# A change to a kernel

A Trainium2 kernel in Tile for eight cores. Each change is traced through the code before it is run; then its result is given, and at the end why.

## The inputs

From the reference program:

~~~python
D_MODEL = 1024
BATCH = 1
SEQ = 1024
DEPTH = 1
DEC_BATCH = 1
DEC_SEQ = 1024
PAST_LEN = 128
ATT_HEADS = 8
HEAD_DIM = 64
ATT_WIDTH = ATT_HEADS * HEAD_DIM
SSM_WIDTH = D_MODEL - ATT_WIDTH
SSM_GROUP_CH = 16
SSM_GROUPS = SSM_WIDTH // SSM_GROUP_CH
SSM_STATE = 64
MIX_WIDTH = ATT_WIDTH + SSM_WIDTH
IN_COLS = 3 * ATT_WIDTH + SSM_WIDTH
D_FF = 4 * D_MODEL
PLE_DIM = 256
NUM_BUCKETS = 32
REL_MAX_DISTANCE = 1024
DIL_WINDOWS = (128, 512, 2048)
DIL_RATES = (1, 4, 16)
DT_MIN = 0.001
DT_MAX = 0.1
RMS_EPS = 1e-6
NEG_INF = -1e30
kernel_name = 'hybrid_s5_dilated_attention_encoder'
_first_inputs = setup_float32
_narrow_inputs = setup_float32
~~~

The reference program's inputs, by name, type and shape, before any split over the cores:

~~~text
x_prompt: bfloat16 [1, 1024, 1024]
x_sample: bfloat16 [1, 1024, 1024]
p_prompt: bfloat16 [1, 1, 1024, 256]
p_sample: bfloat16 [1, 1, 1024, 256]
rel_bias: bfloat16 [32, 8]
g_mix: bfloat16 [1, 1024]
w_in: bfloat16 [1, 1024, 2048]
ssm_a_re: bfloat16 [1, 2, 32, 64]
ssm_a_im: bfloat16 [1, 2, 32, 64]
ssm_log_dt: bfloat16 [1, 2, 32]
ssm_b_re: bfloat16 [1, 2, 32, 64, 16]
ssm_b_im: bfloat16 [1, 2, 32, 64, 16]
ssm_c_re: bfloat16 [1, 2, 32, 16, 64]
ssm_c_im: bfloat16 [1, 2, 32, 16, 64]
ssm_d: bfloat16 [1, 32, 16]
w_glu: bfloat16 [1, 512, 512]
b_glu: bfloat16 [1, 512]
g_att_out: bfloat16 [1, 512]
g_ssm_out: bfloat16 [1, 512]
w_out: bfloat16 [1, 1024, 1024]
g_mlp: bfloat16 [1, 1024]
w_mlp1: bfloat16 [1, 1024, 4096]
w_mlp2: bfloat16 [1, 4096, 1024]
g_ple: bfloat16 [1, 1024]
w_ple_gate: bfloat16 [1, 1024, 1024]
w_ple_proj: bfloat16 [1, 256, 1024]
g_final: bfloat16 [1024]
~~~

## The kernel

This version passes the check below. Parts that the changes do not touch are left out, as marked.

~~~python
import math
import numpy as np
import ml_dtypes
from concourse import bass, mybir
BF = mybir.dt.bfloat16
F32 = mybir.dt.float32
ACTF = mybir.ActivationFunctionType
ALU = mybir.AluOpType
AX = mybir.AxisListType
NEG = -30000.0
EPS = 1e-6
TWO_PI = 6.283185
J4 = ("core_b", "hbm")
LS = 896
def input_shard_spec():
    return {
        "rel_bias": (None, J4),
        "ssm_a_re": (None, None, J4, None),
        "ssm_a_im": (None, None, J4, None),
        "ssm_log_dt": (None, None, J4),
        "ssm_b_re": (None, None, J4, None, None),
        "ssm_b_im": (None, None, J4, None, None),
        "ssm_c_re": (None, None, J4, None, None),
        "ssm_c_im": (None, None, J4, None, None),
        "ssm_d": (None, J4, None),
    }
def _bucket(delta):
    n = -delta
    ret = np.where(n < 0, 16, 0)
    n = np.abs(n)
    nf = np.maximum(n, 1).astype(np.float32)
    large = 8 + (np.log(nf / np.float32(8)) / np.float32(math.log(128.0)) * np.float32(8)).astype(np.int32)
    large = np.minimum(large, 15)
    return ret + np.where(n < 8, n, large)
def _bias_tables():
    dls, stats = [], []
    for sgn in (1, -1):
        dl = sgn * (np.arange(384) - 191)
        dls.append(dl)
        stats.append(np.where(np.abs(dl) <= 64, 0.0, NEG))
        dl = sgn * 4 * (np.arange(512) - 255)
        mult = (np.abs(dl) <= 256).astype(np.float64) + (dl % 16 == 0)
        dls.append(dl)
        stats.append(np.where(mult > 0, np.log(np.maximum(mult, 1.0)), NEG))
    dl = np.concatenate(dls)
    st = np.concatenate(stats).astype(np.float32)
    oh = (np.arange(32)[:, None] == _bucket(dl)[None, :]).astype(np.float32)
    return oh, np.stack([st, st])
def kernel(tc, ins, outs):
    nc = tc.nc
    bf16 = ml_dtypes.bfloat16
    groups = [list(range(8))]
    pid = nc.partition_id()
    jj = pid % 4
    cb = np.zeros((128, 128 * 3 + 32 + 1), np.float32)
    cb[:, 0:128] = np.eye(128)
# ... lines 57 to 68 left out
    LT = oh.shape[1]
# ... lines 70 to 73 left out
    d_vec = nc.dram_tensor("bias_vec", [2, LT], BF)
    from contextlib import ExitStack
    es = ExitStack()
    pool = es.enter_context(tc.sbuf_pool(name="main", bufs=1))
    psum = es.enter_context(tc.psum_pool(name="ps", bufs=5))
    def sb(name, shape, dt, off):
        return pool.tile(shape, dt, name=name, offset=off)
    def ps(name, shape=(128, 512), dt=F32):
        return psum.tile(list(shape), dt, name=name, tag="ps")
    def ps2(name):
        return psum.tile([128, 512], F32, name=name, tag="ps2", bufs=3)
    K = 1024
    w1 = [None] * 8
    wo = sb("wo", [128, 8, 1024], BF, 64 * K)
    wp = sb("wp", [128, 2, 1024], BF, 96 * K)
    wgl = sb("wgl", [128, 4, 512], BF, 100 * K)
# ... lines 90 to 92 left out
    small = 105 * K + 512
    xown = sb("xown", [128, 2, 1024], BF, 107 * K)
    rec_g = sb("rec_g", [128, 8, 128], BF, 111 * K)
    rec_a = sb("rec_a", [128, 8, 128], BF, 113 * K)
    AB = 115 * K
# ... lines 98 to 130 left out
    SC = 48 * K
# ... lines 132 to 137 left out
    SP = mybir.EngineType.SP
    spo = tc.manual_schedule(engines={SP})
    spo.__enter__()
    xin2 = [sb(f"xin{q}", [128, 2, 1024], BF, 24 * K + q * 4 * K) for q in range(4)]
    nc.sync.dma_start(out=c_b[:], in_=d_cb[:, :])
    for q in range(4):
        nc.sync.dma_start(out=xin2[q][:], in_=xpc[:, 2 * q:2 * q + 2, :], cond=(pid < 4))
    for q in (0, 1, -1, 3, 2):
        if q < 0:
            for u in range(4):
                nc.sync.dma_start(out=xin2[u][:], in_=xqc[:, 2 * u:2 * u + 2, :], cond=(pid >= 4))
            continue
        nc.sync.dma_start(out=wi[:, :, q * 128:(q + 1) * 128], in_=wiv[:, :, bass.ds(jj * 128 + q * 512, 128)])
    so = [small]
    def sm(name, shape, dt):
        n = 1
        for s in shape[1:]:
            n *= s
        b = n * (2 if dt == BF else 4)
        b = (b + 31) // 32 * 32
        t = sb(name, shape, dt, so[0])
        so[0] += b
        assert so[0] <= 107 * K
        return t
    po = [80 * K]
    def pr(name, shape, dt):
        n = 1
        for s in shape[1:]:
            n *= s
        b = n * (2 if dt == BF else 4)
        b = (b + 31) // 32 * 32
        t = sb(name, shape, dt, po[0])
        po[0] += b
        assert po[0] <= 94 * K, po[0]
        return t
    c_f = pr("c_f", [128, 328], F32)
    kvt = c_f[:, 0:72]
# ... lines 175 to 205 left out
    nc.gpsimd.memset(ceps[:], EPS)
    def rstd(dst, ss, scale, eps):
        nc.gpsimd.tensor_scalar(out=dst, in0=ss, scalar1=scale, scalar2=eps, op0=ALU.mult, op1=ALU.add)
        nc.gpsimd.tensor_tensor(out=dst, in0=dst, in1=cneg[:], op=ALU.pow)
    def load_w1(ks, eng=None):
        w1v = ins["w_mlp1"][0].rearrange("(k p) n -> p k n", p=128)
        for k in ks:
            w1[k] = sb(f"w1_{k}", [128, 4096], BF, 8 * K * k)
            (eng or nc.sync).dma_start(out=w1[k][:], in_=w1v[:, k, :])
    EN = mybir.EngineType
    mix = tc.manual_schedule(engines={EN.PE, EN.DVE, EN.Activation, EN.Pool})
    mix.__enter__()
    MAGIC = 12582912.0
    sl = [slice(0, 512), slice(512, 1024)]
    def tt(o_, a, b, op):
        nc.vector.tensor_tensor(out=o_, in0=a, in1=b, op=op)
    def frac(x, tmp, wr):
        nc.vector.tensor_scalar(out=tmp, in0=x, scalar1=MAGIC, scalar2=MAGIC, op0=ALU.add, op1=ALU.subtract)
        nc.vector.tensor_tensor(out=wr, in0=x, in1=tmp, op=ALU.subtract)
    halfpi = pr("halfpi", [128, 1], F32)
# ... lines 226 to 235 left out
    def xt(t):
        return xin2[t // 2][:, t % 2, :]
    def sq(t):
        jk = pool.tile([128, 1024], BF, name="jk", offset=junk_off)
        if t in (3, 5):
            nc.vector.tensor_tensor_reduce(out=jk[:], in0=xt(t), in1=xt(t), scale=1.0, scalar=0.0, op0=ALU.mult,
                                           op1=ALU.add, accum_out=ssx[:, t:t + 1])
        else:
            nc.scalar.activation(out=jk[:], in_=xt(t), func=ACTF.Square, accum_out=ssx[:, t:t + 1])
        rstd(rsx[:, t:t + 1], ssx[:, t:t + 1], 1.0 / 1024, EPS)
    def xs(t):
        xsl[t] = pool.tile([128, 1024], BF, name="xs", offset=xsc_off, bufs=2)
        nc.vector.tensor_scalar(out=xsl[t][:], in0=xt(t), scalar1=rsx[:, t:t + 1], scalar2=None, op0=ALU.mult)
        pxl[t] = ps("px", (128, 8, 128), BF)
        for k in range(8):
            nc.tensor.transpose(pxl[t][:, k, :], xsl[t][:, k * 128:(k + 1) * 128], ident)
    def ev(t, act):
        (nc.scalar.copy if act else nc.vector.tensor_copy)(xT[:, :, t * 128:(t + 1) * 128], pxl[t][:])
    dtc = pr("dtc", [8, 2], F32)
    pa = pr("pa", [8, 4, 128], F32)
# ... lines 256 to 304 left out
        for i, P in enumerate((Pre, Pim)):
# ... lines 306 to 326 left out
    def biasvec():
        for c0 in range(0, LT, 512):
            n = min(512, LT - c0)
            pb = ps("pb")
            nc.tensor.matmul(pb[0:2, 0:n], lhsT=rb[:], rhs=oht[:, c0:c0 + n], start=True, stop=True)
            nc.vector.tensor_tensor(out=bvec[:, c0:c0 + n], in0=pb[0:2, 0:n], in1=stt[:, c0:c0 + n], op=ALU.add)
    gmx = sm("gmx", [128, 8], F32)
    def gains():
        pg = ps("pg", (128, 1024), BF)
        nc.tensor.transpose(pg[:, 0:8], growm[:], ident[0:8, 0:8])
        nc.vector.tensor_copy(gmx[:], pg[:, 0:8])
    def wfold(ks):
        for k in ks:
            nc.vector.tensor_scalar(out=wi[:, k, :], in0=wi[:, k, :], scalar1=gmx[:, k:k + 1], scalar2=None, op0=ALU.mult)
# ... lines 341 to 378 left out
    def hankel(h, off, dims):
        base = d_vec[h, off:off + 1]
        return bass.AP(base.tensor, base.offset, dims)
    for h in range(2):
        for s, dst in ((0, brev), (1, biasT)):
# ... lines 384 to 400 left out
    load_w1((0, 1, 2))
    def zmm(q, hf, nat=False):
        pz = ps("pz")
        for k in range(8):
# ... lines 405 to 421 left out
    def drain(*gs):
        for g in gs:
            for _ in g:
                pass
# ... lines 426 to 434 left out
        def Pb(P):
            return P[:, d * 4:(d + 1) * 4, sx].rearrange("p q s -> p s q").unsqueeze(3).to_broadcast([128, 8, 4, 16])
        def Bb(i):
            return bb[:, i, d * 4:(d + 1) * 4, :].unsqueeze(1).to_broadcast([128, 8, 4, 16])
# ... lines 439 to 469 left out
        def Pc(P):
            return P[:, d * 4:(d + 1) * 4, :].unsqueeze(3).to_broadcast([128, 4, 9, 16])
        def Cc(ri):
            return Csb[:, d * 2 + ri].unsqueeze(2).to_broadcast([128, 4, 9, 16])
        tv = [ca_t[d][:, i, :].rearrange("p (q s h) -> p q s h", q=4, s=9) for i in range(4)]
        for i, (P, ri) in enumerate(((Pre, 0), (Pim, 1), (Pim, 0), (Pre, 1))):
            nc.gpsimd.tensor_tensor(out=tv[i], in0=Pc(P), in1=Cc(ri), op=ALU.mult)
    def CA(d):
        tv = [ca_t[d][:, i, :].rearrange("p (q s h) -> p q s h", q=4, s=9) for i in range(4)]
        for g in range(2):
            r = slice(64 * g, 64 * g + 64)
            tt(CAbd[r, d, 0, :, :, g, :], tv[0][r], tv[1][r], ALU.subtract)
            nc.vector.scalar_tensor_tensor(
                out=CAbd[r, d, 1, :, :, g, :].rearrange("p q s h -> p (q s) h"),
                in0=tv[2][r].rearrange("p q s h -> p (q s) h"), scalar=-1.0,
                in1=tv[3][r].rearrange("p q s h -> p (q s) h"), op0=ALU.mult, op1=ALU.subtract)
    BAT = sb("BAT", [128, 2, 2, 8, 128], BF, SC)
    Bp0 = pr("Bp0", [128, 2, 2, 128], BF)
    def bat(d):
        nc.gpsimd.tensor_copy(Bp0[:, d], BAbd[:, d, :, 0 if d == 0 else 7].rearrange("p r a b c -> p r (a b c)"))
        for ri in range(2):
            pt = ps("pt", (128, 8, 128), BF)
            for s in range(8):
                nc.tensor.transpose(pt[:, s, :], BAbd[:, d, ri, s].rearrange("p a b c -> p (a b c)"), ident)
                if s % 2:
                    yield
            nc.scalar.copy(BAT[:, d, ri], pt[:])
    sinT = sb("sinT", [128, 8, 128], BF, sin_off)
    cosT = sb("cosT", [128, 8, 128], BF, 94 * K)
    nc.scalar.activation(out=sinT[:], in_=e_f[:], func=ACTF.Sin, scale=TWO_PI)
    nc.scalar.activation(out=e_f[:], in_=e_f[:], func=ACTF.Abs)
    nc.scalar.activation(out=cosT[:], in_=e_f[:], func=ACTF.Sin, scale=-TWO_PI, bias=halfpi[:])
    Xsb = sb("Xsb", [128, 2, 8, 128], BF, xsb_off)
    def chunk():
        psx = [ps(f"psx{p}") for p in range(4)]
        for d in range(2):
            for ri in range(2):
                c0 = (d * 2 + ri) * 128
                for t in range(8):
                    for p in range(4):
                        rr = slice(32 * p, 32 * p + 32)
                        nc.tensor.matmul(psx[p][:, c0:c0 + 128], lhsT=BAT[rr, d, ri, 7 - t, :],
                                         rhs=uT[rr, t * 128:(t + 1) * 128], start=(t == 0), stop=(t == 7),
                                         tile_position=(32 * p, 0))
        CA(0)
        for p in range(4):
            v = psx[p][:].rearrange("p (a b) -> p a b", a=4)
            cp = nc.scalar.copy if p < 2 else nc.vector.tensor_copy
            cp(Xsb[:, :, p, :], v[:, 0:2, :])
            cp(Xsb[:, :, 4 + p, :], v[:, 2:4, 127::-1])
        CA(1)
    def cls(t, r, a=None):
        v = t.rearrange("p (m r) -> p r m", r=4)[:, r, :]
        return v if a is None else v[:, a * 128:(a + 1) * 128]
    def win(i):
        return max(0, 128 * i - 64), min(1024, 128 * i + 192)
    UN = [(0, 0), (0, 7)] + [(0, i) for i in range(1, 7)] + [(1, i) for i in range(8)]
    R1 = sb("R1", [65, 1024], BF, xin_off + 5 * K)
    def wid(u):
        return 192 if u in ((0, 0), (0, 7)) else 256
    def spair(h, n):
        Q, Kt = (qA, kA) if h == 0 else (qB, kB)
        mc = 64 if h == 0 else 0
        pS = ps2("pS")
        for e in range(2):
            kd, i = UN[2 * n + e]
            w = wid((kd, i))
            if kd == 0:
                w0, w1_ = win(i)
                nc.tensor.matmul(pS[:, 256 * e:256 * e + w], lhsT=Q[:, 128 * i:128 * i + 128], rhs=Kt[:, w0:w1_],
                                 start=True, stop=True)
            else:
                nc.tensor.matmul(pS[:, 256 * e:256 * e + w], lhsT=cls(Q[:], i // 2, i % 2), rhs=cls(Kt[:], i // 2),
                                 start=True, stop=True)
        for e in range(2):
            kd, i = UN[2 * n + e]
            w = wid((kd, i))
            a0 = (win(i)[0] - (128 * i - 64)) if kd == 0 else 384 - 128 * (i % 2)
            js = pool.tile([128, 256], BF, name="js", offset=junk_off, bufs=2)
            nc.vector.tensor_tensor_reduce(out=js[:, 0:w], in0=pS[:, 256 * e:256 * e + w], in1=biasS[:, h, a0:a0 + w],
                                           scale=1.0, scalar=-1e30, op0=ALU.add, op1=ALU.max,
                                           accum_out=mst[:, 8 * kd + i, mc:mc + 1])
    def rows(h):
        Q = qA if h == 0 else qB
        ms, pr_ = (slice(0, 65), slice(64, 65)) if h == 0 else (slice(0, 1), slice(0, 1))
        pr4s = []
        for b in range(2):
            pr1 = ps("pr1")
            for i in range(4):
                nc.tensor.matmul(pr1[ms, i * 128:i * 128 + 128], lhsT=mst[:, 4 * b + i, ms], rhs=nident, start=True, stop=True)
            nc.scalar.copy(R1[pr_, sl[b]], pr1[pr_, :])
        for b in range(2):
            pr4 = ps("pr4")
            pr4s.append(pr4)
            for i in range(4):
                nc.tensor.matmul(pr4[ms, i * 128:i * 128 + 128], lhsT=mst[:, 8 + 4 * b + i, ms], rhs=nident, start=True, stop=True)
        for b in range(2):
            tt(Q[pr_, :].rearrange("p (m r) -> p r m", r=4)[:, 2 * b:2 * b + 2],
# ... lines 568 to 574 left out
    def vlay():
        for V in (V1, V2):
            pv = ps("pv", (128, 8, 128), BF)
            for i in range(8):
                src = vT[:, i * 128:(i + 1) * 128] if V is V1 else cls(vT[:], i // 2, i % 2)
                nc.tensor.transpose(pv[:, i, :], src, ident)
                if i % 4 == 3:
                    yield
            nc.vector.tensor_copy(V[:, :, 0, 0:64], pv[:, :, 0:64])
            nc.scalar.copy(V[:, :, 1, 64:128], pv[:, :, 64:128])
    dumm = sm("dumm", [128, 1], F32)
    def preload(f):
        nc.scalar.activation(out=dumm[:], in_=ceps[:], func=f)
    def take(g, n):
        for _ in range(n):
            if next(g, None) is None and False:
                break
    def chain(*gs):
        for g in gs:
            yield from g
    fill = chain(bat(0), bat(1), zmm(3, 0), zmm(3, 1), zmm(2, 0, True), zmm(2, 1, True), vlay())
    for n in range(8):
        spair(0, n)
# ... lines 598 to 603 left out
    drain(fill)
    preload(ACTF.Exp)
    chunk()
    PT_off = AB + 10 * K
    pocp = sb("pocp", [128, 2, 512], F32, AB)
    rD = sb("rD", [128, 1024], F32, AB + 14 * K)
    pO = {}
    def tpair(h, n):
        Q, Kt = (qA, kA) if h == 0 else (qB, kB)
        pT = ps2("pT")
        for e in range(2):
            kd, i = UN[2 * n + e]
            w = wid((kd, i))
            o_ = pT[:, 256 * e:256 * e + w]
            if kd == 0:
                w0, w1_ = win(i)
                a0 = w0 - (128 * i - 64)
                nc.tensor.matmul(o_, lhsT=Kt[:, 128 * i:128 * i + 128], rhs=Q[:, w0:w1_], start=True, stop=False)
            else:
                a0 = 384 - 128 * (i % 2)
                nc.tensor.matmul(o_, lhsT=cls(Kt[:], i // 2, i % 2), rhs=cls(Q[:], i // 2), start=True, stop=False)
            nc.tensor.matmul(o_, lhsT=jrev, rhs=biasT[:, h, a0:a0 + w], start=False, stop=True)
        w = wid(UN[2 * n])
        PT = pool.tile([128, 2, 256], BF, name="PT", offset=PT_off, bufs=4)
        nc.scalar.activation(out=PT[:, :, 0:w], in_=pT[:].rearrange("p (e c) -> p e c", e=2)[:, :, 0:w], func=ACTF.Exp)
        return PT
    def opair(h, n, PT):
        po_ = pO[h]
        for e in range(2):
            kd, i = UN[2 * n + e]
            w = wid((kd, i))
            if kd == 1:
                r = i // 2
                oc = (r % 2) * 256
                nc.tensor.matmul(po_[r // 2][:, oc:oc + 256], lhsT=V2[:, i, h, :], rhs=PT[:, e, :],
                                 start=(i % 4 == 0), stop=False, skip_group_check=True)
            else:
                w0, w1_ = win(i)
                pv_ = PT[:, e, 0:w].rearrange("p (m r) -> p r m", r=4)
                for b in range(2):
                    nc.tensor.matmul(po_[b][:].rearrange("p (r m) -> p r m", r=2)[:, :, w0 // 4:w1_ // 4],
                                     lhsT=V1[:, i, h, :], rhs=pv_[:, 2 * b:2 * b + 2], start=False, stop=(i == 7 and n == 0),
                                     skip_group_check=True)
    ORD = [4, 5, 6, 7, 1, 2, 3, 0]
    def att(h, at=-1, hook=None):
        pO[h] = [ps(f"po{h}{b}") for b in range(2)]
        prev = []
        for q_, n in enumerate(ORD):
            if q_ == at:
                hook()
            prev.append((n, tpair(h, n)))
            if len(prev) > 2:
                opair(h, *prev.pop(0))
        for x_ in prev:
            opair(h, *x_)
    pkt = {}
    def mk_pk():
        pk = pkt[0] = ps("pk")
        for p in range(4):
            for d in range(2):
                i0 = 0 if d == 0 else 1
                for ri in range(2):
                    nc.tensor.matmul(pk[32 * p:32 * p + 32, d * 256:(d + 1) * 256],
                                     lhsT=Bp0[:, d, ri, 32 * p:32 * p + 32],
                                     rhs=CAbd[:, d, ri, p, i0:i0 + 8].rearrange("p s a b -> p (s a b)"),
                                     start=(ri == 0), stop=(ri == 1), tile_position=(0, 32 * p))
    att(0, 5, mk_pk)
    for b in range(2):
        nc.scalar.copy(pocp[:, b, :], pO[0][b][:])
    lam = sb("lam", [128, 8, 128], F32, lam_off)
    nc.gpsimd.tensor_copy(lam[:], lam8[:].unsqueeze(2).to_broadcast([128, 8, 128]))
# ... lines 675 to 688 left out
    def lamscan(ri):
        nc.vector.tensor_tensor_scan(out=Gt[:, ri, :], data0=lamf, data1=Zt[:, ri, :], initial=0.0,
                                     op0=ALU.mult, op1=ALU.add)
    tt(r1[:], X0, cf_, ALU.mult)
    tt(r2[:], X1, sf_, ALU.mult)
    tt(Zt[:, 0, :], r1[:], r2[:], ALU.add)
    lamscan(0)
    nc.vector.tensor_copy(dcolf[:], dcol[:])
# ... lines 697 to 699 left out
    pkv = pkt[0][:].rearrange("p (d s q) -> p d s q", d=2, s=8)
    tt(dg[:], dg[:], pkv[:, 0, 0, :], ALU.add)
    tt(KTc[:, 7, :], dg[:], pkv[:, 1, 7, :], ALU.add)
    nc.vector.tensor_copy(KTc[:, 8:15, :], pkv[:, 0, 1:8, :])
    nc.vector.tensor_copy(KTc[:, 0:7, :], pkv[:, 1, 0:7, :])
    for p in range(4):
        r = slice(32 * p, 32 * p + 32)
        nc.gpsimd.tensor_copy(KTbd[r, :, 32 * p:32 * p + 32], KTc[r])
    H = Xsb
    nc.gpsimd.memset(H[:, :, 0:4, 0:1], 0.0)
    nc.gpsimd.memset(H[:, :, 4:8, 127:128], 0.0)
    tt(Zt[:, 1, :], r3[:], r4[:], ALU.subtract)
    lamscan(1)
    def v8(x):
        return x.rearrange("p (a b) -> p a b", a=8)
    for ri in range(2):
        a_, b_ = (r1, r2) if ri == 0 else (r3, r4)
        tt(a_[:], Gt[:, 0, :], cf_ if ri == 0 else sf_, ALU.mult)
        tt(b_[:], Gt[:, 1, :], sf_ if ri == 0 else cf_, ALU.mult)
        op = ALU.subtract if ri == 0 else ALU.add
        tt(H[:, ri, 0:4, 1:128], v8(a_[:])[:, 0:4, 0:127], v8(b_[:])[:, 0:4, 0:127], op)
        tt(H[:, ri, 4:8, 126::-1], v8(a_[:])[:, 4:8, 0:127], v8(b_[:])[:, 4:8, 0:127], op)
    pg2 = ps("pg2", (128, 1024), BF)
    nc.tensor.transpose(pg2[:, 0:28], grow[:], ident[0:28, 0:28])
    nc.vector.tensor_copy(gcol[:, 8:36], pg2[:, 0:28])
    nc.vector.tensor_scalar(out=bgh[:], in0=gcol[:, 32:36], scalar1=0.5, scalar2=None, op0=ALU.mult)
    att(1)
    preload(ACTF.Gelu_apprx_tanh)
    py = [ps(f"py{i}") for i in range(2)]
    for b in range(2):
        for n, dl in enumerate([0] + [x for x in range(-7, 8) if x != 0]):
            lo = max(4 * b, dl, 0)
            hi = min(4 * b + 4, 8 + dl, 8)
            if lo >= hi:
                continue
            nc.tensor.matmul(py[b][:, (lo - 4 * b) * 128:(hi - 4 * b) * 128], lhsT=KTbd[:, 7 + dl, :],
                             rhs=uT[:, (lo - dl) * 128:(hi - dl) * 128], start=(n == 0), stop=False,
                             skip_group_check=True)
    for t in range(8):
        for d in range(2):
            idx = t + 1 if d == 0 else t
            for ri in range(2):
                for p in range(4):
                    nc.tensor.matmul(py[t // 4][32 * p:32 * p + 32, (t % 4) * 128:(t % 4) * 128 + 128],
                                     lhsT=CAbd[:, d, ri, p, idx].rearrange("p a b -> p (a b)"),
                                     rhs=H[:, ri, d * 4 + p, :], start=False, stop=(d == 1 and ri == 1),
                                     tile_position=(0, 32 * p), skip_group_check=True)
    def nat(x, b):
        return x.rearrange("p (th tm c) -> p tm th c", th=2, tm=4)[:, 2 * b:2 * b + 2]
    def rmv(x):
        return x.rearrange("p (tm c th) -> p tm th c", tm=2, th=2)
    hs = [(slice(0, 64), slice(64, 128)), (slice(64, 128), slice(0, 64))]
    src = [[pocp[:, 0, :], pocp[:, 1, :]], [pO[1][0][:], pO[1][1][:]]]
    asend = sb("asend", [128, 8, 128], BF, asend_off)
    av = asend[:].rearrange("p t c -> p (t c)")
    for h in range(2):
        nr, dr = hs[h]
        for b in range(2):
            nc.vector.reciprocal(nat(rD[nr, :], b), rmv(src[h][b][dr, :]))
        for b in range(2):
            tt(nat(av[nr, :], b), rmv(src[h][b][nr, :]), nat(rD[nr, :], b), ALU.mult)
    gsend = sb("gsend", [128, 8, 128], BF, gsend_off)
    for b in range(2):
        nc.scalar.activation(out=gsend[:].rearrange("p t c -> p (t c)")[:, sl[b]], in_=py[b][:], func=ACTF.Gelu_apprx_tanh)
    pT_ = sb("pT_", [128, 2, 2, 128], BF, 80 * K)
    ppl = sb("ppl", [128, 2, 1024], BF, AB + 83 * K)
    pq = psum.tile([128, 4, 128], BF, name="pq", tag="ps2", bufs=3)
    for s in range(2):
        for k in range(2):
            nc.tensor.transpose(pq[:, s * 2 + k, :], pown[:, s, k * 128:(k + 1) * 128], ident)
    nc.scalar.copy(pT_[:].rearrange("p a b c -> p (a b) c"), pq[:])
    for s in range(2):
        for c in range(2):
            pp2 = ps2("pp2")
            for k in range(2):
                nc.tensor.matmul(pp2[:], lhsT=pT_[:, s, k, :], rhs=wp[:, k, c * 512:(c + 1) * 512], start=(k == 0), stop=(k == 1))
            nc.scalar.mul(ppl[:, s, sl[c]], pp2[:], 0.5)
    load_w1((5, 6, 4, 3))
    with tc.collective(replica_groups=groups, shared_outs=[rec_a[:], rec_g[:]], sems=2) as cc:
        s0, s1 = cc.sems
        i0 = cc.remote_dma_broadcast_einops(rec_a[:], asend[:], remote_sem=s0, rearrange="R P S F -> S P R F")
        i1 = cc.remote_dma_broadcast_einops(rec_g[:], gsend[:], remote_sem=s1, rearrange="R P S F -> S P R F")
        cc.wait_inc(s0, i0, acquire=[rec_a[:]])
        cc.wait_inc(s1, i1, acquire=[rec_g[:]])
    load_w1((7,), nc.gpsimd)
    w2 = sb("w2", [128, 32, 1024], BF, AB)
    w2v = ins["w_mlp2"][0].rearrange("(k p) n -> p k n", p=128)
    for i in range(8):
        nc.gpsimd.dma_start(out=w2[:, i * 4:(i + 1) * 4, :], in_=w2v[:, i * 4:(i + 1) * 4, :])
    wg = sb("wg", [128, 8, 1024], BF, 80 * K)
    wgv = ins["w_ple_gate"][0].rearrange("(k p) n -> p k n", p=128)
    o = AB + 64 * K
    hres = sb("hres", [128, 2, 1024], F32, o); o += 8 * K
    sT = sb("sT", [128, 4, 256], BF, o); o += 2 * K
    th_off = o; o += 1 * K
    fT = sb("fT", [128, 8, 256], BF, o); o += 4 * K
    hbf = sb("hbf", [128, 2, 1024], BF, o); o += 4 * K
    o += 4 * K
    gfin = sb("gfin", [128, 1024], BF, o); o += 2 * K
    sqa = sb("sqa", [128, 8, 128], BF, 98 * K)
    rl_off = AB + 72 * K
    assert o <= 212800, o
    hT = sb("hT", [128, 32, 256], BF, 64 * K)
    gat = [sb(f"gat{i}", [128, 8, 1024], BF, 16 * K * i) for i in range(2)]
    nc.sync.dma_start(out=gfin[:], in_=ins["g_final"].rearrange("(o d) -> o d", o=1).to_broadcast([128, 1024]))
    for k in range(8):
        nc.vector.tensor_scalar(out=wo[:, k, :], in0=wo[:, k, :], scalar1=gcol[:, 24 + k:25 + k], scalar2=None, op0=ALU.mult)
    rm = sm("rm", [128, 2], F32)
    rm2 = sm("rm2", [128, 2], F32)
    rp = sm("rp", [128, 2], F32)
    rf = sm("rf", [128, 2], F32)
    sse = sm("sse", [128, 16], F32)
    rr4 = sm("rr4", [128, 4], F32)
    rgv = rec_g[:].rearrange("p (s j) c -> p j s c", s=2)
    tt(sqa[:], rec_a[:], rec_a[:], ALU.mult)
    pss = ps("pss")
    for s in range(2):
        for k in range(4):
            nc.tensor.matmul(pss[:, s:s + 1], lhsT=sqa[:, 4 * s + k, :], rhs=ones, start=(k == 0), stop=(k == 3))
    for m in range(4):
        pgl = ps2("pgl")
        for k in range(4):
            nc.tensor.matmul(pgl[:, 0:256].rearrange("p (s c) -> p s c", s=2), lhsT=wgl[:, k, m * 128:(m + 1) * 128],
                             rhs=rgv[:, k], start=(k == 0), stop=(k == 3))
        th = pool.tile([128, 256], BF, name="th", offset=th_off, bufs=2)
        nc.scalar.activation(out=th[:], in_=pgl[:, 0:256], func=ACTF.Tanh, scale=0.5, bias=bgh[:, m:m + 1])
        nc.vector.scalar_tensor_tensor(out=sT[:, m, :].rearrange("p (s c) -> p s c", s=2),
                                       in0=th[:].rearrange("p (s c) -> p s c", s=2), scalar=1.0,
                                       in1=rgv[:, m], op0=ALU.add, op1=ALU.mult)
    sqs = sb("sqs", [128, 4, 256], BF, 96 * K)
    tt(sqs[:], sT[:], sT[:], ALU.mult)
    pat_ = {}
    def watt(s):
        for c in range(2):
            pat_[s, c] = ps("pa_")
            for k in range(4):
                nc.tensor.matmul(pat_[s, c][:], lhsT=rec_a[:, 4 * s + k, :], rhs=wo[:, k, c * 512:(c + 1) * 512], start=(k == 0), stop=(k == 3))
    watt(0)
    for s in range(2):
        for k in range(4):
            nc.tensor.matmul(pss[:, 2 + s:3 + s], lhsT=sqs[:, k, s * 128:(s + 1) * 128], rhs=ones, start=(k == 0), stop=(k == 3))
    nc.vector.tensor_scalar(out=rr4[:, 0:2], in0=pss[:, 0:2], scalar1=1.0 / 512, scalar2=EPS, op0=ALU.mult, op1=ALU.add)
    nc.vector.tensor_scalar(out=rr4[:, 2:4], in0=pss[:, 2:4], scalar1=1.0 / 512, scalar2=4 * EPS, op0=ALU.mult, op1=ALU.add)
    nc.gpsimd.tensor_tensor(out=rr4[:], in0=rr4[:], in1=cneg[:].to_broadcast([128, 4]), op=ALU.pow)
    watt(1)
    def att_ev(s):
        for c in range(2):
            nc.vector.scalar_tensor_tensor(out=hres[:, s, sl[c]], in0=pat_[s, c][:], scalar=rr4[:, s:s + 1], in1=xown[:, s, sl[c]],
                                           op0=ALU.mult, op1=ALU.add)
    def halves(s, c, gc, dst, q):
        nc.scalar.copy(hbf[:, s, sl[c]], hres[:, s, sl[c]])
        def tr():
            ph = ps("ph", (128, 4, 128), BF)
            for k in range(4):
                nc.tensor.transpose(ph[:, k, :], hbf[:, s, (4 * c + k) * 128:(4 * c + k + 1) * 128], ident)
            g = gcol[:, gc + 4 * c:gc + 4 * c + 4].unsqueeze(2).to_broadcast([128, 4, 128])
            tt(dst[:, 4 * c:4 * c + 4, s * 128:(s + 1) * 128], ph[:], g, ALU.mult)
            sqr(s, c, q)
        return tr
    def sqr(s, c, q):
        jk = pool.tile([128, 512], BF, name="jk2", offset=AB + 73 * K)
        nc.scalar.activation(out=jk[:], in_=hres[:, s, sl[c]], func=ACTF.Square, accum_out=sse[:, q + 2 * s + c:q + 2 * s + c + 1])
    def rms(dst, s, q):
        nc.gpsimd.tensor_tensor(out=dst, in0=sse[:, q + 2 * s:q + 2 * s + 1], in1=sse[:, q + 2 * s + 1:q + 2 * s + 2], op=ALU.add)
        rstd(dst, dst, 1.0 / 1024, EPS)
    att_ev(0)
    pend = []
    for s in range(2):
        for c in range(2):
            pb_ = ps2("pb_")
            for k in range(4):
                nc.tensor.matmul(pb_[:], lhsT=sT[:, k, s * 128:(s + 1) * 128], rhs=wo[:, 4 + k, c * 512:(c + 1) * 512], start=(k == 0), stop=(k == 3))
            nc.vector.scalar_tensor_tensor(out=hres[:, s, sl[c]], in0=pb_[:], scalar=rr4[:, 2 + s:3 + s], in1=hres[:, s, sl[c]],
                                           op0=ALU.mult, op1=ALU.add)
            pend.append(halves(s, c, 8, fT, 0))
            if len(pend) > 1:
                pend.pop(0)()
        if s == 0:
            att_ev(1)
    pend.pop(0)()
    for s in range(2):
        rms(rm[:, s:s + 1], s, 0)
        nc.gpsimd.tensor_tensor(out=rm2[:, s:s + 1], in0=rm[:, s:s + 1], in1=rm[:, s:s + 1], op=ALU.mult)
    for i in range(2):
        nc.gpsimd.dma_start(out=wg[:, i * 4:(i + 1) * 4, :], in_=wgv[:, i * 4:(i + 1) * 4, :])
    for m in range(16):
        pm = ps("pm")
        for u in range(2):
            for k in range(8):
                nc.tensor.matmul(pm[:, u * 256:(u + 1) * 256], lhsT=w1[k][:, (2 * m + u) * 128:(2 * m + u + 1) * 128],
                                 rhs=fT[:, k, :], start=(k == 0), stop=(k == 7))
        rl = pool.tile([128, 512], BF, name="rl", offset=rl_off, bufs=2)
        nc.scalar.activation(out=rl[:], in_=pm[:], func=ACTF.Relu)
        tt(hT[:, 2 * m:2 * m + 2, :].rearrange("p a b -> p (a b)"), rl[:], rl[:], ALU.mult)
    eT = sb("eT", [128, 8, 256], BF, AB + 75 * K)
    obf = sb("obf", [128, 2, 1024], BF, 48 * K)
    pend = []
    def mlp2(s, c):
        p2 = ps("p2")
        for k in range(32):
            nc.tensor.matmul(p2[:], lhsT=hT[:, k, s * 128:(s + 1) * 128], rhs=w2[:, k, c * 512:(c + 1) * 512],
                             start=(k == 0), stop=(k == 31))
            if k == 9 and pend:
                pend.pop(0)()
        nc.vector.scalar_tensor_tensor(out=hres[:, s, sl[c]], in0=p2[:], scalar=rm2[:, s:s + 1], in1=hres[:, s, sl[c]],
                                       op0=ALU.mult, op1=ALU.add)
        pend.append(halves(s, c, 16, eT, 4))
    def rpl(s):
        rms(rp[:, s:s + 1], s, 4)
        nc.gpsimd.tensor_scalar(out=rp[:, s:s + 1], in0=rp[:, s:s + 1], scalar1=0.5, scalar2=None, op0=ALU.mult)
    pes = {}
    def gmm(s, c, ks):
        if ks[0] == 0:
            pes[s, c] = ps2("pe_")
        for k in ks:
            nc.tensor.matmul(pes[s, c][:], lhsT=eT[:, k, s * 128:(s + 1) * 128], rhs=wg[:, k, c * 512:(c + 1) * 512],
                             start=(k == 0), stop=(k == 7))
    def gev(s, c):
        tg = pool.tile([128, 512], BF, name="tg", offset=rl_off, bufs=2)
        nc.scalar.activation(out=tg[:], in_=pes[s, c][:], func=ACTF.Tanh, scale=rp[:, s:s + 1])
        tg2 = pool.tile([128, 512], BF, name="tg2", offset=AB + 74 * K)
        nc.vector.scalar_tensor_tensor(out=tg2[:], in0=tg[:], scalar=1.0, in1=ppl[:, s, sl[c]], op0=ALU.add, op1=ALU.mult)
        tt(hres[:, s, sl[c]], hres[:, s, sl[c]], tg2[:], ALU.add)
        sqr(s, c, 8)
    def final(s):
        rms(rf[:, s:s + 1], s, 8)
        for c in range(2):
            nc.vector.scalar_tensor_tensor(out=obf[:, s, sl[c]], in0=hres[:, s, sl[c]], scalar=rf[:, s:s + 1], in1=gfin[:, sl[c]], op0=ALU.mult, op1=ALU.mult)
    lo4, hi4 = (0, 1, 2, 3), (4, 5, 6, 7)
    with tc.collective(replica_groups=groups, shared_outs=[gat[0][:], gat[1][:]], sems=2) as cc:
        s0, s1 = cc.sems
        mlp2(0, 0)
        mlp2(0, 1)
        mlp2(1, 0)
        rpl(0)
        for c in range(2):
            gmm(0, c, lo4 + hi4)
            gev(0, c)
        final(0)
        i0 = cc.remote_dma_broadcast_einops(gat[0][:], obf[:, 0, :], remote_sem=s0, repeat="R P F -> S P R F")
        mlp2(1, 1)
        gmm(1, 0, lo4)
        gmm(1, 1, lo4)
        pend.pop(0)()
        rpl(1)
        cc.wait_inc(s0, i0, acquire=[gat[0][:]])
        nc.sync.dma_start(out=outs[0][0].rearrange("(c t) d -> c t d", t=8), in_=gat[0][:])
        for c in range(2):
            gmm(1, c, hi4)
            gev(1, c)
        final(1)
        i1 = cc.remote_dma_broadcast_einops(gat[1][:], obf[:, 1, :], remote_sem=s1, repeat="R P F -> S P R F")
        cc.wait_inc(s1, i1, acquire=[gat[1][:]])
        nc.sync.dma_start(out=outs[1][0].rearrange("(c t) d -> c t d", t=8), in_=gat[1][:])
    mix.__exit__(None, None, None)
    spo.__exit__(None, None, None)
    es.close()
~~~

## The check

Each version is built for the chip and then run in the instruction-level simulator with its race detector on. The run must end, and the outputs must be finite and agree with the reference within bounds. A version can fail by a data race, a semaphore race, a deadlock, NaN or inf, wrong values, a read of memory that it has not written, or a refusal by the build. The simulator fills memory that was never written with NaN and refuses most reads of bytes that still belong to an earlier tile. Tile gives a tile its slot at its first write; tiles of one tag take their slots in the order in which the code first writes them, while other ready work may be reordered; a deadlock over slots is found when the kernel is built.

## Change 1, to the kernel above

~~~diff
--- before.py
+++ after.py
@@ -2,6 +2,7 @@
 import numpy as np
 import ml_dtypes
 from concourse import bass, mybir
+from concourse.libnrt import PhysicalAddress, get_dma_mask_from_physical, logical_to_physical_core_id
 BF = mybir.dt.bfloat16
 F32 = mybir.dt.float32
 ACTF = mybir.ActivationFunctionType
@@ -724,6 +725,18 @@
     nc.vector.tensor_copy(gcol[:, 8:36], pg2[:, 0:28])
     nc.vector.tensor_scalar(out=bgh[:], in0=gcol[:, 32:36], scalar1=0.5, scalar2=None, op0=ALU.mult)
     att(1)
+    def nat(x, b):
+        return x.rearrange("p (th tm c) -> p tm th c", th=2, tm=4)[:, 2 * b:2 * b + 2]
+    def rmv(x):
+        return x.rearrange("p (tm c th) -> p tm th c", tm=2, th=2)
+    hs = [(slice(0, 64), slice(64, 128)), (slice(64, 128), slice(0, 64))]
+    src = [[pocp[:, 0, :], pocp[:, 1, :]], [pO[1][0][:], pO[1][1][:]]]
+    for b in range(2):
+        for h in range(2):
+            nr, dr = hs[h]
+            nc.scalar.activation(out=nat(rD[nr, :], b), in_=rmv(src[h][b][dr, :]), func=ACTF.Ln)
+    for b in range(2):
+        nc.scalar.activation(out=nat(rD[:, :], b), in_=nat(rD[:, :], b), func=ACTF.Exp, scale=-1.0)
     preload(ACTF.Gelu_apprx_tanh)
     py = [ps(f"py{i}") for i in range(2)]
     for b in range(2):
@@ -744,19 +757,11 @@
                                      lhsT=CAbd[:, d, ri, p, idx].rearrange("p a b -> p (a b)"),
                                      rhs=H[:, ri, d * 4 + p, :], start=False, stop=(d == 1 and ri == 1),
                                      tile_position=(0, 32 * p), skip_group_check=True)
-    def nat(x, b):
-        return x.rearrange("p (th tm c) -> p tm th c", th=2, tm=4)[:, 2 * b:2 * b + 2]
-    def rmv(x):
-        return x.rearrange("p (tm c th) -> p tm th c", tm=2, th=2)
-    hs = [(slice(0, 64), slice(64, 128)), (slice(64, 128), slice(0, 64))]
-    src = [[pocp[:, 0, :], pocp[:, 1, :]], [pO[1][0][:], pO[1][1][:]]]
     asend = sb("asend", [128, 8, 128], BF, asend_off)
     av = asend[:].rearrange("p t c -> p (t c)")
-    for h in range(2):
-        nr, dr = hs[h]
-        for b in range(2):
-            nc.vector.reciprocal(nat(rD[nr, :], b), rmv(src[h][b][dr, :]))
-        for b in range(2):
+    for b in range(2):
+        for h in range(2):
+            nr, dr = hs[h]
             tt(nat(av[nr, :], b), rmv(src[h][b][nr, :]), nat(rD[nr, :], b), ALU.mult)
     gsend = sb("gsend", [128, 8, 128], BF, gsend_off)
     for b in range(2):
@@ -777,8 +782,8 @@
     load_w1((5, 6, 4, 3))
     with tc.collective(replica_groups=groups, shared_outs=[rec_a[:], rec_g[:]], sems=2) as cc:
         s0, s1 = cc.sems
+        i1 = cc.remote_dma_broadcast_einops(rec_g[:], gsend[:], remote_sem=s1, rearrange="R P S F -> S P R F")
         i0 = cc.remote_dma_broadcast_einops(rec_a[:], asend[:], remote_sem=s0, rearrange="R P S F -> S P R F")
-        i1 = cc.remote_dma_broadcast_einops(rec_g[:], gsend[:], remote_sem=s1, rearrange="R P S F -> S P R F")
         cc.wait_inc(s0, i0, acquire=[rec_a[:]])
         cc.wait_inc(s1, i1, acquire=[rec_g[:]])
     load_w1((7,), nc.gpsimd)
@@ -842,11 +847,14 @@
     nc.vector.tensor_scalar(out=rr4[:, 2:4], in0=pss[:, 2:4], scalar1=1.0 / 512, scalar2=4 * EPS, op0=ALU.mult, op1=ALU.add)
     nc.gpsimd.tensor_tensor(out=rr4[:], in0=rr4[:], in1=cneg[:].to_broadcast([128, 4]), op=ALU.pow)
     watt(1)
-    def att_ev(s):
-        for c in range(2):
-            nc.vector.scalar_tensor_tensor(out=hres[:, s, sl[c]], in0=pat_[s, c][:], scalar=rr4[:, s:s + 1], in1=xown[:, s, sl[c]],
-                                           op0=ALU.mult, op1=ALU.add)
-    def halves(s, c, gc, dst, q):
+    def att_ev(s, c):
+        if c == 0:
+            nc.vector.scalar_tensor_tensor(out=hres[:, s, sl[c]], in0=pat_[s, c][:], scalar=rr4[:, s:s + 1],
+                                           in1=xown[:, s, sl[c]], op0=ALU.mult, op1=ALU.add)
+        else:
+            nc.scalar.mul(hres[:, s, sl[c]], pat_[s, c][:], rr4[:, s:s + 1])
+            nc.gpsimd.tensor_tensor(out=hres[:, s, sl[c]], in0=hres[:, s, sl[c]], in1=xown[:, s, sl[c]], op=ALU.add)
+    def halves(s, c, gc, dst):
         nc.scalar.copy(hbf[:, s, sl[c]], hres[:, s, sl[c]])
         def tr():
             ph = ps("ph", (128, 4, 128), BF)
@@ -854,7 +862,6 @@
                 nc.tensor.transpose(ph[:, k, :], hbf[:, s, (4 * c + k) * 128:(4 * c + k + 1) * 128], ident)
             g = gcol[:, gc + 4 * c:gc + 4 * c + 4].unsqueeze(2).to_broadcast([128, 4, 128])
             tt(dst[:, 4 * c:4 * c + 4, s * 128:(s + 1) * 128], ph[:], g, ALU.mult)
-            sqr(s, c, q)
         return tr
     def sqr(s, c, q):
         jk = pool.tile([128, 512], BF, name="jk2", offset=AB + 73 * K)
@@ -862,35 +869,57 @@
     def rms(dst, s, q):
         nc.gpsimd.tensor_tensor(out=dst, in0=sse[:, q + 2 * s:q + 2 * s + 1], in1=sse[:, q + 2 * s + 1:q + 2 * s + 2], op=ALU.add)
         rstd(dst, dst, 1.0 / 1024, EPS)
-    att_ev(0)
-    pend = []
+    pbs = {}
+    def wssm(s, c):
+        pbs[s, c] = ps2("pb_")
+        for k in range(4):
+            nc.tensor.matmul(pbs[s, c][:], lhsT=sT[:, k, s * 128:(s + 1) * 128], rhs=wo[:, 4 + k, c * 512:(c + 1) * 512], start=(k == 0), stop=(k == 3))
+    def ssm_ev(s, c):
+        nc.vector.scalar_tensor_tensor(out=hres[:, s, sl[c]], in0=pbs[s, c][:], scalar=rr4[:, 2 + s:3 + s], in1=hres[:, s, sl[c]],
+                                       op0=ALU.mult, op1=ALU.add)
+        return halves(s, c, 8, fT)
+    pms = {}
+    def mlp1(m, ks):
+        if ks[0] == 0:
+            pms[m] = ps("pm")
+        for u in range(2):
+            for k in ks:
+                nc.tensor.matmul(pms[m][:, u * 256:(u + 1) * 256], lhsT=w1[k][:, (2 * m + u) * 128:(2 * m + u + 1) * 128],
+                                 rhs=fT[:, k, :], start=(u == 0 and k == 0), stop=(k == 7), skip_group_check=True)
+    def mlp1_ev(m):
+        rl = pool.tile([128, 512], BF, name="rl", offset=rl_off, bufs=2)
+        nc.scalar.activation(out=rl[:], in_=pms[m][:], func=ACTF.Relu)
+        tt(hT[:, 2 * m:2 * m + 2, :].rearrange("p a b -> p (a b)"), rl[:], rl[:], ALU.mult)
+    lo4, hi4 = (0, 1, 2, 3), (4, 5, 6, 7)
+    att_ev(0, 0)
+    att_ev(1, 0)
+    att_ev(0, 1)
+    att_ev(1, 1)
+    wssm(0, 0)
+    t00 = ssm_ev(0, 0)
+    wssm(1, 0)
+    t10 = ssm_ev(1, 0)
+    wssm(0, 1)
+    t00()
+    t01 = ssm_ev(0, 1)
+    wssm(1, 1)
+    t10()
+    t11 = ssm_ev(1, 1)
+    mlp1(0, lo4)
+    t01()
+    mlp1(1, lo4)
+    t11()
+    mlp1(2, lo4)
     for s in range(2):
         for c in range(2):
-            pb_ = ps2("pb_")
-            for k in range(4):
-                nc.tensor.matmul(pb_[:], lhsT=sT[:, k, s * 128:(s + 1) * 128], rhs=wo[:, 4 + k, c * 512:(c + 1) * 512], start=(k == 0), stop=(k == 3))
-            nc.vector.scalar_tensor_tensor(out=hres[:, s, sl[c]], in0=pb_[:], scalar=rr4[:, 2 + s:3 + s], in1=hres[:, s, sl[c]],
-                                           op0=ALU.mult, op1=ALU.add)
-            pend.append(halves(s, c, 8, fT, 0))
-            if len(pend) > 1:
-                pend.pop(0)()
-        if s == 0:
-            att_ev(1)
-    pend.pop(0)()
-    for s in range(2):
+            sqr(s, c, 0)
         rms(rm[:, s:s + 1], s, 0)
         nc.gpsimd.tensor_tensor(out=rm2[:, s:s + 1], in0=rm[:, s:s + 1], in1=rm[:, s:s + 1], op=ALU.mult)
     for i in range(2):
         nc.gpsimd.dma_start(out=wg[:, i * 4:(i + 1) * 4, :], in_=wgv[:, i * 4:(i + 1) * 4, :])
     for m in range(16):
-        pm = ps("pm")
-        for u in range(2):
-            for k in range(8):
-                nc.tensor.matmul(pm[:, u * 256:(u + 1) * 256], lhsT=w1[k][:, (2 * m + u) * 128:(2 * m + u + 1) * 128],
-                                 rhs=fT[:, k, :], start=(k == 0), stop=(k == 7))
-        rl = pool.tile([128, 512], BF, name="rl", offset=rl_off, bufs=2)
-        nc.scalar.activation(out=rl[:], in_=pm[:], func=ACTF.Relu)
-        tt(hT[:, 2 * m:2 * m + 2, :].rearrange("p a b -> p (a b)"), rl[:], rl[:], ALU.mult)
+        mlp1(m, hi4 if m < 3 else lo4 + hi4)
+        mlp1_ev(m)
     eT = sb("eT", [128, 8, 256], BF, AB + 75 * K)
     obf = sb("obf", [128, 2, 1024], BF, 48 * K)
     pend = []
@@ -903,7 +932,8 @@
                 pend.pop(0)()
         nc.vector.scalar_tensor_tensor(out=hres[:, s, sl[c]], in0=p2[:], scalar=rm2[:, s:s + 1], in1=hres[:, s, sl[c]],
                                        op0=ALU.mult, op1=ALU.add)
-        pend.append(halves(s, c, 16, eT, 4))
+        pend.append(halves(s, c, 16, eT))
+        sqr(s, c, 4)
     def rpl(s):
         rms(rp[:, s:s + 1], s, 4)
         nc.gpsimd.tensor_scalar(out=rp[:, s:s + 1], in0=rp[:, s:s + 1], scalar1=0.5, scalar2=None, op0=ALU.mult)
@@ -914,43 +944,68 @@
         for k in ks:
             nc.tensor.matmul(pes[s, c][:], lhsT=eT[:, k, s * 128:(s + 1) * 128], rhs=wg[:, k, c * 512:(c + 1) * 512],
                              start=(k == 0), stop=(k == 7))
-    def gev(s, c):
-        tg = pool.tile([128, 512], BF, name="tg", offset=rl_off, bufs=2)
-        nc.scalar.activation(out=tg[:], in_=pes[s, c][:], func=ACTF.Tanh, scale=rp[:, s:s + 1])
+    hg = sb("hg", [128, 2, 1024], F32, 32 * K)
+    tgs = {}
+    def gtanh(s, c):
+        tgs[s, c] = pool.tile([128, 512], BF, name="tg", offset=rl_off, bufs=2)
+        nc.scalar.activation(out=tgs[s, c][:], in_=pes[s, c][:], func=ACTF.Tanh, scale=rp[:, s:s + 1])
+    def gadd(s, c):
         tg2 = pool.tile([128, 512], BF, name="tg2", offset=AB + 74 * K)
-        nc.vector.scalar_tensor_tensor(out=tg2[:], in0=tg[:], scalar=1.0, in1=ppl[:, s, sl[c]], op0=ALU.add, op1=ALU.mult)
+        nc.vector.scalar_tensor_tensor(out=tg2[:], in0=tgs[s, c][:], scalar=1.0, in1=ppl[:, s, sl[c]], op0=ALU.add, op1=ALU.mult)
         tt(hres[:, s, sl[c]], hres[:, s, sl[c]], tg2[:], ALU.add)
         sqr(s, c, 8)
     def final(s):
         rms(rf[:, s:s + 1], s, 8)
         for c in range(2):
-            nc.vector.scalar_tensor_tensor(out=obf[:, s, sl[c]], in0=hres[:, s, sl[c]], scalar=rf[:, s:s + 1], in1=gfin[:, sl[c]], op0=ALU.mult, op1=ALU.mult)
-    lo4, hi4 = (0, 1, 2, 3), (4, 5, 6, 7)
+            tt(hg[:, s, sl[c]], hres[:, s, sl[c]], gfin[:, sl[c]], ALU.mult)
+        nc.scalar.mul(obf[:, s, sl[0]], hg[:, s, sl[0]], rf[:, s:s + 1])
+        nc.vector.tensor_scalar(out=obf[:, s, sl[1]], in0=hg[:, s, sl[1]], scalar1=rf[:, s:s + 1], scalar2=None, op0=ALU.mult)
+    def on_root(fn):
+        for arm in tc.SwitchCoreId([EN.Pool]):
+            base = arm.logical - arm.logical % 8
+            phys = [logical_to_physical_core_id(base + r, arm.node_id_4) for r in range(8)]
+            fn(arm, phys)
+    def send(s):
+        def f(arm, phys):
+            r = arm.logical % 8
+            pa = PhysicalAddress.from_phys(phys[0], node_id=arm.node_id_4)
+            cc.remote_dma(gat[s][:, r, :], obf[:, s, :], remote_sem=cc.sems[s], pid=pa.pnc, routing_id=pa.rid,
+                          dma_engine_mask=get_dma_mask_from_physical(phys[r], phys[0]))
+        on_root(f)
+    def recv(s):
+        def f(arm, phys):
+            if arm.logical % 8 == 0:
+                n = sum(get_dma_mask_from_physical(p, phys[0]).bit_count() for p in phys)
+                cc.wait_inc(cc.sems[s], n, acquire=[gat[s][:]])
+        on_root(f)
+        nc.sync.dma_start(out=outs[s][0].rearrange("(c t) d -> c t d", t=8), in_=gat[s][:])
     with tc.collective(replica_groups=groups, shared_outs=[gat[0][:], gat[1][:]], sems=2) as cc:
-        s0, s1 = cc.sems
         mlp2(0, 0)
         mlp2(0, 1)
         mlp2(1, 0)
         rpl(0)
         for c in range(2):
             gmm(0, c, lo4 + hi4)
-            gev(0, c)
+            gtanh(0, c)
+        for c in range(2):
+            gadd(0, c)
         final(0)
-        i0 = cc.remote_dma_broadcast_einops(gat[0][:], obf[:, 0, :], remote_sem=s0, repeat="R P F -> S P R F")
+        send(0)
         mlp2(1, 1)
         gmm(1, 0, lo4)
-        gmm(1, 1, lo4)
+        gmm(1, 1, (0, 1))
         pend.pop(0)()
         rpl(1)
-        cc.wait_inc(s0, i0, acquire=[gat[0][:]])
-        nc.sync.dma_start(out=outs[0][0].rearrange("(c t) d -> c t d", t=8), in_=gat[0][:])
+        recv(0)
+        gmm(1, 1, (2, 3))
         for c in range(2):
             gmm(1, c, hi4)
-            gev(1, c)
+            gtanh(1, c)
+        for c in range(2):
+            gadd(1, c)
         final(1)
-        i1 = cc.remote_dma_broadcast_einops(gat[1][:], obf[:, 1, :], remote_sem=s1, repeat="R P F -> S P R F")
-        cc.wait_inc(s1, i1, acquire=[gat[1][:]])
-        nc.sync.dma_start(out=outs[1][0].rearrange("(c t) d -> c t d", t=8), in_=gat[1][:])
+        send(1)
+        recv(1)
     mix.__exit__(None, None, None)
     spo.__exit__(None, None, None)
     es.close()
~~~

### Trace

1. The diff in order.
   - Import of three physical-core helpers.
   - Softmax denominators: DVE `reciprocal` becomes ScalarE `Ln` plus `Exp` into `rD`, moved ahead of the `py` matmuls. `asend` loop order changes.
   - First collective: the `gsend` broadcast is issued before `asend`.
   - `att_ev(s, c)`: c=1 goes through ScalarE and Pool. `sqr` leaves `halves`.
   - `wssm`, `ssm_ev`, `mlp1`, `mlp1_ev` replace inline loops (tags `ps`, `ps2`).
   - `mlp2` calls `sqr(s, c, 4)` itself.
   - `gev` splits into `gtanh` and `gadd`. New `hg`: F32, 8 KiB at 32K.
   - The final broadcasts become `send`/`recv` to one root, under `SwitchCoreId` on Pool.

2. Denominators. Is `nat`/`rmv` legal on ScalarE? `nat(rD[nr, :], b)` is 64 x 2 x 2 x 128, and `rmv` of 512 columns is the same shape with element step 2. Inputs are `pocp` (SBUF) and `pO[1]` (PSUM, fp32), both readable by ScalarE. Output starts at partition 0 while input starts at 64; the old `reciprocal` had the same shift on DVE, and the Trainium skill does not say that ScalarE differs. The four `Ln` trips (b=0,1; h=0,1) cover partitions 0-63 and 64-127 of both halves before `Exp` with `scale=-1.0` reads `rD[:, :]`. Every byte read is written; exp(-ln D) is 1/D for D>0. D is a softmax sum shifted by its maximum, so it is positive.

3. `rD` is now written earlier. It spans AB+14K to AB+18K. `PT` is 1 KiB x 4 at AB+10K, ending at AB+14K, and `pocp` ends at AB+4K. Offsets of `KTbd`, `CAbd` and `uT` stand in left-out lines, so an overlap with those cannot be decided here.

4. PSUM around `py`: `pO[1]` holds two of five `ps` slots, `py` takes two more. `Ln` on `pO[1]` precedes the `tt` that frees it. No new tile is requested, so the count holds.

5. First collective. `s0` still pairs with `i0`, `s1` with `i1`, and both sources are written before the block. Swapping the issue lines mixes no semaphore.

6. `att_ev`, c=1: `nc.scalar.mul(hres, pat_, rr4[:, s:s+1])` reads PSUM on ScalarE; Pool then adds `hres` and `xown`, both SBUF, so the no-PSUM rule for Pool is kept. `ssm_ev(0, 1)` reads `hres` after that add, as a tracked dependency.

7. Tag `ps`, five slots: `pss`, then four `pat_`. Next first writes: ph(0,0), ph(1,0), pm0, ph(0,1), pm1, ph(1,1), pm2. The first five need `pss` and the four `pat_` released; all those readers (`rr4`, `att_ev`) are issued earlier. ph(1,1) needs ph(0,0) freed by t00's `tt`; pm2 needs ph(1,0) freed by t10's. Live at the peak: pm0, pm1, pm2 plus transposes, within five. pm3 then takes a freed slot. Tag `ps2`: four `pbs` in three slots; the fourth waits for `ssm_ev(0, 0)`, issued before it on DVE. No cycle.

8. Does `mlp1` accumulate correctly? m=0: u=0,k=0 has start, clearing bits over the whole bank in four quadrants. u=1,k=0 has no start, finds its columns' bits clear and overwrites. k=1..3 add. Later `hi4` adds k=4..7 to both halves; nothing starts that bank in between, as transposes go to other banks. Middle m=8 runs all eight k in one call; m=15 likewise. This is the first of the two idioms in the Trainium skill's PSUM page.
   `fT` chunks 0-3 are written by t00 and t10 before `mlp1(0, lo4)`; chunks 4-7 by t01 and t11 before `hi4`.

9. `sqr` moved. For q=0 columns 0..3 are written before each `rms`. For q=4, `mlp2(0,0)` and `mlp2(0,1)` write columns 4 and 5 before `rpl(0)`; columns 6 and 7 come before `rpl(1)`. `hT` at 64K overlays `wo`, and its first write `mlp1_ev(0)` follows all `wssm` matmuls.

10. Scratch overlap: `tg` is 1 KiB x 2 at AB+72K, so one slot is AB+73K, exactly `jk2`. Now `gtanh(0,0)` and `gtanh(0,1)` fill both slots, and `sqr(0,0,8)` wants AB+73K before `gadd(0,1)` has read its `tg`. Is this a cycle? ScalarE's `sqr(0,0,8)` waits for release of that `tg`. Its reader is DVE's second `tg2` instruction, which needs `ppl`, that `tg` and the first `tg2` freed by the preceding DVE `tt`. None of these waits for `sqr`. DVE proceeds, the slot frees, ScalarE resumes. In the s=1 trip the same chain holds whichever slot is at AB+73K. It costs delay only.

11. `hg` at 32K-40K overlays `w1_4`; `gat` covers 0-32K and `obf` 48K-52K, so no clash. The last `w1` reads precede `final(0)`. `gmm(1,1,(0,1))` allocates and starts, (2,3) and `hi4` continue, and k=7 stops: eight products. `pend` pops: (1,0) inside `mlp2(1,1)` at k=9, before `gmm(1,0,lo4)`; (1,1) before `hi4`.

12. Gather. Core r writes `gat[s][:, r, :]` on `phys[0]`, raising `cc.sems[s]`; eight disjoint slices. The root waits for n, the sum of mask bit counts over eight senders. Each s has its own semaphore, so increments of s=0 and s=1 do not mix. Whether a masked remote DMA raises exactly its bit count is builder behaviour not visible here; n is derived from the same mask function and arguments as the send.

13. Cores 1-7: `nc.sync.dma_start(out=outs[s][0]..., in_=gat[s][:])` is outside the arm, with no `cond`. On those cores nobody writes `gat`. Is it unwritten memory? 0-32K held `w1_0` to `w1_3`, so the bytes are finite old weights, not NaN, and each tile is claimed in the collective through `shared_outs`. The copies on cores 1-7 are wrong. That matters if those cores' outputs are compared, or if the ownership check works per core on remote-written tiles. No line settles either; the design is deliberate root-only collection (`on_root`, `arm.logical % 8 == 0`).

14. Weighing. Arithmetic, slots and accumulation bits all close. The riskiest access is the unconditional output copy from `gat` on the seven cores that receive nothing; `shared_outs=[gat[0][:], gat[1][:]]` gives the tile its place, and the root's `wait_inc` orders the copy that counts. If it fails, a refused stale read there comes first, wrong values on other cores next. The forecast is a pass, with real doubt on that line.

Verdict before the run: it passes the check (chance of passing: 60 in 100).

### Result

The version read memory that it had not written, or went out of bounds.

~~~text
concourse.bass_interp.WorkerFailure: Worker process crashed during simulation: 2 (exit code 1), 4 (exit code 1), 7 (exit code 1)
Worker 2 raised RuntimeError: Attempt to read data for sbuf tensor gat0_1429 (id: 181) accessed memory that's potentially conflicting with
- w1_0_439 (line 81, id: 85)
- w1_1_441 (line 81, id: 86)
~~~

## Trying a fix

Step 13 found it: `recv(0)` copies `gat0` out on every core. `gat0` covers 0-16K, the bytes of `w1_0` and `w1_1`, and workers 2, 4 and 7 receive nothing there. The shared copy line needs the root's condition, which also mends `gat1`.

~~~diff
--- before.py
+++ after.py
@@ -979,5 +979,5 @@
                 cc.wait_inc(cc.sems[s], n, acquire=[gat[s][:]])
         on_root(f)
-        nc.sync.dma_start(out=outs[s][0].rearrange("(c t) d -> c t d", t=8), in_=gat[s][:])
+        nc.sync.dma_start(out=outs[s][0].rearrange("(c t) d -> c t d", t=8), in_=gat[s][:], cond=(pid < 1))
     with tc.collective(replica_groups=groups, shared_outs=[gat[0][:], gat[1][:]], sems=2) as cc:
         mlp2(0, 0)
~~~

With one group of eight, `pid < 1` selects the core whose arm announces the receive, so only the core that holds all eight slices reads `gat`. No tile or slot is added. Two doubts remain: the outputs of the other seven cores stay unwritten and may be compared, and the remote sends or the announced count may hide a second fault. The root-only design and the existing use of `cond` make a pass more likely. Chance of passing: 77 in 100.

The patched version passed the check.

The run confirms that the copy on cores 1 to 7 was the whole refusal: with `cond=(pid < 1)` the version passes, so the unwritten outputs of those cores did not fail this check. It was not run on a chip. The patch cures the fault, adds no order and gives up nothing of the change. The condition on the copy of `gat[1]` was tested only together with that of `gat[0]`.

## Why change 1 failed

The deciding rule is the check's: most reads of bytes that still belong to an earlier tile are refused, whatever values they hold, and this copy's read of `gat` is one of them. The `wait_inc` stands under `if arm.logical % 8 == 0` and only orders reads after arrivals, so it gives no data to a core that receives none. Before the change, each core's slice was pushed into `gat` on all eight cores, so the same copy without a condition was covered everywhere.

On a chip, the seven other cores would copy finite old weight bytes into their `outs[s]` without a fault. If each core has its own output and only the root's is read, nothing is harmed; if the output is common, stale data could overwrite the result. The printed code does not settle which.

The trace in hindsight. Step 13 found the place and quoted the copy "outside the arm, with no `cond`", then let it go: "each tile is claimed in the collective through `shared_outs`" and "No line settles either". The first was assumed; `shared_outs` writes no bytes. The check itself speaks to the second: it refuses most reads of bytes that still belong to an earlier tile, and step 13 had just named those tiles, `w1_0` to `w1_3`. Step 14 foresaw "a refused stale read" and still forecast a pass.

Step 9 is loose on q=0: by the first `rms` only columns 0 and 1 are written, and that `rms` reads no others, so its conclusion holds.

To carry over. When a broadcast to all cores becomes a send to one root, check every later read of the receive buffer for a condition that keeps it on the root; on the other cores, unless something else writes the buffer there first, the bytes still belong to whatever tile held them.
